# A change to a kernel

A Trainium2 kernel in raw Bass. Each change is traced through the code before it is run; then its result is given, and at the end why.

## The inputs

From the reference program:

~~~python
D_MODEL = 1024
BATCH = 1
SEQ = 128
DEPTH = 2
DEC_BATCH = 1
DEC_SEQ = 256
PAST_LEN = 128
GRID_W = 64
N_MOD = 6
EPS = 1e-6
POOL_WIDTH = 256
POOL_GROUPS = 4
POOL_GROUP_CH = POOL_WIDTH // POOL_GROUPS
POOL_WINDOWS = (2, 4, 8, 16)
SSD_WIDTH = 256
SSD_HEAD_DIM = 64
SSD_HEADS = SSD_WIDTH // SSD_HEAD_DIM
SSD_GROUPS = 2
SSD_STATE = 128
SSD_CONV = 5
SSD_CHUNK = 128
SSD_CONV_CH = SSD_WIDTH + 2 * SSD_GROUPS * SSD_STATE
ATT_HEADS = 4
ATT_HEAD_DIM = 64
ATT_QK = 2 * ATT_HEAD_DIM
ATT_V = 2 * ATT_HEAD_DIM
ATT_WIDTH = ATT_HEADS * ATT_V
Q_BLOCK = 128
ROPE_THETA = 10000.0
MIX_WIDTH = POOL_WIDTH + SSD_WIDTH + ATT_WIDTH
IN_COLS = POOL_WIDTH + SSD_WIDTH + SSD_CONV_CH + 2 * SSD_HEADS + 2 * ATT_HEADS * ATT_QK + ATT_HEADS * ATT_V
PEER_HEADS = 8
PEER_KEYS = 128
PEER_EXPERTS = PEER_KEYS * PEER_KEYS
PEER_TOPK = 16
PEER_QDIM = 256
PEER_HALF = PEER_QDIM // 2
PEER_BLOCK = 128
kernel_name = "hybrid_pool_ssd_diffattn_peer_dit_step"
~~~

The reference program's inputs, by name, type and shape:

~~~text
x_prompt: float32 [1, 128, 1024]
x_sample: float32 [1, 256, 1024]
cache_attn_k: float32 [1, 2, 128, 4, 128]
cache_attn_v: float32 [1, 2, 128, 4, 128]
state_ssd_fwd: float32 [1, 2, 4, 64, 128]
state_ssd_bwd: float32 [1, 2, 4, 64, 128]
c: float32 [1, 1024]
c_ctx: float32 [1024]
mod_w: float32 [2, 1024, 6144]
mod_b: float32 [2, 6144]
norm1_w: float32 [2, 1024]
norm2_w: float32 [2, 1024]
w_in: float32 [2, 1024, 2824]
pool_w: float32 [2, 4, 64, 64]
pool_scale: float32 [2, 256]
ssd_conv_w: float32 [2, 768, 5]
ssd_conv_b: float32 [2, 768]
ssd_A_log: float32 [2, 2, 4]
ssd_dt_bias: float32 [2, 2, 4]
ssd_D: float32 [2, 2, 4]
ssd_norm_w: float32 [2, 256]
attn_lambda: float32 [2, 4, 64]
attn_subln_w: float32 [2, 128]
w_out: float32 [2, 1024, 1024]
peer_wq: float32 [2, 1024, 2048]
peer_keys: float32 [2, 2, 8, 128, 128]
peer_u: float32 [2, 16384, 1024]
peer_v: float32 [2, 16384, 1024]
final_norm_w: float32 [1024]
~~~

## The kernel

This version passes the check below. Parts that the changes do not touch are left out, as marked.

~~~python
from contextlib import ExitStack
import numpy as np
import concourse.bass as bass
from concourse import mybir
ALU = mybir.AluOpType
ACT = mybir.ActivationFunctionType
F32 = mybir.dt.float32
U32 = mybir.dt.uint32
AX_X = mybir.AxisListType.X
P = 128
D = 1024
DB = D // P
DEPTH = 2
EPS = 1e-6
POOL_WINDOWS = (2, 4, 8, 16)
GRID_W = 64
SSD_HEADS = 4
CONV_BLOCKS = 6
TAPS = 5
ATT_HEADS = 4
ATT_SCALE = 64 ** -0.5
PEER_HEADS = 8
TOPK = 16
EXPERTS = 128 * 128
PICKS = PEER_HEADS * TOPK
CHUNK = 512
BANKS = 8
RING = 8
TURN = 16
PART = 8
NEG = -1e30
LOWEST = -3.0e38
STEPS = 2 * DEPTH
W_SLOTS = 2
MOD_ORDER = (2, 3, 0, 1, 4, 5, 8, 9, 6, 7, 10, 11)
MOD_SCALES = (2, 3, 8, 9)
MOD_AT = {"summed": (4,), "states": (5,), "scanned": (8,), ("head", 0): (9,), ("head", 1): (6,), ("head", 2): (7,),
          "late": (10, 11)}
W_IN = {"pz": (0, 512), "xb0": (512, 512), "xb1": (1024, 264), "q": (1288, 512), "k": (1800, 512), "v": (2312, 512)}
def shape_constants():
    j, i = np.arange(P)[:, None], np.arange(P)[None, :]
    parts = {
        "ident": (j == i).astype(np.float32),
        "tri": np.concatenate([(j <= i), (j >= i)], 1).astype(np.float32),
        "mask": np.concatenate([np.where(j <= i, 0.0, NEG), np.where(j >= i, 0.0, NEG)], 1),
        "ones": np.ones((P, P)),
        "iota": np.tile(np.arange(TOPK, dtype=np.float32), (P, 1)),
    }
    n = np.arange(2 * P)
    inv = 1.0 / (np.float32(10000.0) ** (np.arange(0, 32, 2, dtype=np.float32) / np.float32(32)))
    row = (n // GRID_W).astype(np.float32)[:, None] * inv.astype(np.float32)
    col = (n % GRID_W).astype(np.float32)[:, None] * inv.astype(np.float32)
    cos = np.concatenate([np.cos(row), np.cos(row), np.cos(col), np.cos(col)], 1)
    sin = np.concatenate([-np.sin(row), np.sin(row), -np.sin(col), np.sin(col)], 1)
    parts["cos"] = cos.reshape(2, P, 64).transpose(1, 0, 2).reshape(P, 128)
    parts["sin"] = sin.reshape(2, P, 64).transpose(1, 0, 2).reshape(P, 128)
    lam_init = [0.8 - 0.6 * float(np.exp(-0.3 * layer)) for layer in range(DEPTH)]
    parts["lam"] = np.tile(np.array([lam_init + [1.0 - x for x in lam_init]]), (P, 1))
    at, where = 0, {}
    for name, a in parts.items():
        where[name] = (at, a.shape[1])
# ... lines 62 to 73 left out
    def __init__(self, sems, known):
        self.sems, self.known, self.reached, self.total = sems, known, {}, {}
    def mark(self, name, *key, n=1):
        self.total[name] = self.total.get(name, 0) + n
        self.reached[name, *key] = self.total[name]
        return self.sems[name], n
    def after(self, name, *key):
        if not self.known:
            return self.sems[name], 1
        return self.sems[name], self.known[name, *key]
EVENTS = """consts_in x_in cond_in cond_ready par_in par_ready bias_in nw_in row_stored
# ... lines 85 to 88 left out
def build_pass(nc, io, where, known):
    jobs, events = known or ({}, {})
    stack = ExitStack()
    with stack:
        def sb(name, cols, dt=F32, rows=P):
            return stack.enter_context(nc.sbuf_tensor(name, [rows, cols], dt))
        sems = {n: stack.enter_context(nc.semaphore(n)) for n in EVENTS}
        for n in range(BANKS):
            sems["psum_full", n] = stack.enter_context(nc.semaphore(f"psum_full{n}"))
            sems["psum_taken", n] = stack.enter_context(nc.semaphore(f"psum_taken{n}"))
        w_landed = [stack.enter_context(nc.semaphore(f"w_landed{n}")) for n in range(W_SLOTS)]
        row_landed = [stack.enter_context(nc.semaphore(f"row_landed{n}")) for n in range(RING)]
        row_used = stack.enter_context(nc.semaphore("row_used"))
        row_go = stack.enter_context(nc.semaphore("row_go"))
        M = Marks(sems, events)
        mark, after = M.mark, M.after
# ... lines 105 to 111 left out
        rows = [sb(f"rows{n}", D) for n in range(RING)]
# ... lines 113 to 125 left out
        psum = [stack.enter_context(nc.psum_tensor(f"psum{n}", [P, CHUNK], F32)) for n in range(BANKS)]
        def c(name, a=0, n=None):
            at, size = where[name]
            return const[:, at + a:at + (size if n is None else a + n)]
        ident, ones = c("ident"), c("ones")
        tri = [c("tri", 0, P), c("tri", P, P)]
        mask = [c("mask", 0, P), c("mask", P, P)]
        def region(at, n):
            return work[:, at:at + n]
        qk = [region(t * 1024, 1024) for t in range(2)]
        catT = region(0, 2048).rearrange("p (b n) -> p b n", b=8)
        v_nat = [region(2048 + t * 512, 512) for t in range(2)]
        pz = [region(3072 + t * 512, 512) for t in range(2)]
        xraw = region(4096, 1560).rearrange("p (b n) -> p b n", b=6)
        decay = region(4096, 1024)
        conv = region(5656, 1536).rearrange("p (b n) -> p b n", b=6)
        nat = [region(7192 + t * 512, 512) for t in range(2)]
        qT = region(8216, 1024).rearrange("p (h n) -> p h n", h=4)
        kT = region(9240, 1536).rearrange("p (h n) -> p h n", h=4)
        hT = [region(10776, 2048).rearrange("p (b n) -> p b n", b=8),
              region(2048, 2048).rearrange("p (b n) -> p b n", b=8)]
        band = region(10776, 2048)
        prob = [[region(10776 + (2 * a + m) * 384, 384) for m in range(2)] for a in range(2)]
        wT = [region(12312 + a * 384, 384) for a in range(2)]
        k_cached, v_cached = region(13080, 512), region(13592, 512)
        rope_tmp = region(14104, 1024)
        mixed, xw, init_nat = region(14104, 512), region(14616, 512), region(15128, 512)
        enter0, enter1 = region(15640, 512), region(16152, 512)
        y_nat = [region(16664 + t * 256, 256) for t in range(2)]
        o_nat = region(17176, 512)
        pooledT = region(17688, 512).rearrange("p (b n) -> p b n", b=2)
        dta_rep = region(17176, 1024)
        pqT = region(4096, 4096).rearrange("p (b n) -> p b n", b=16)
        keys_nat, keysT = region(8216, 2048), region(10776, 2048)
        scores = region(12824, 2048)
        cand = region(14872, 2048)
        hot = [region(0, 2048), region(2048, 2048)]
        top_v = region(16920, 256)
        top_i = region(17176, 256).bitcast(U32)
        top_f = region(17432, 256)
        best_v = region(17688, 128)
        best_p = region(17816, 128).bitcast(U32)
        half_p = region(17944, 128).bitcast(U32)
        half_f = [region(18072, 128), small[:, 92:220]]
        dtraw = small[:, 0:16]
        ss = small[:, 16:20]
        rstd = small[:, 20:24]
        mx = [small[:, 24 + 2 * a:26 + 2 * a] for a in range(2)]
        sums = [small[:, 28 + 2 * a:30 + 2 * a] for a in range(2)]
        e_sum = small[:, 32:40]
        dot2 = small[:, 40:44]
        cumsum = small[:, 44:92]
        conv_w = par[:, 0:30].rearrange("p (b n) -> p b n", b=6)
        columns = par[:, 30:41]
        conv_b, y_w, pool_s, subln = par[:, 30:36], par[:, 36:38], par[:, 38:40], par[:, 40:41]
        dt_bias, a_log, d_skip = par[:, 42:50], par[:, 50:58], par[:, 58:66]
        d_sum, lam = par[:, 66:70], par[:, 70:71]
        subln_s = par[:, 71:72]
        pool_w = par[:, 72:200].rearrange("p (b n) -> p b n", b=2)
        lam_in = par[:, 200:456]
        dt = par[:, 456:472]
        dta = par[:, 472:488]
        dt_end = par[:, 488:504]
# ... lines 189 to 192 left out
        dt_u = sb("dt_u", 48)
        root, root_bits = sb("root", 8), sb("root_bits", 4, U32)
        def job(pe, *key):
            n = len(numbers)
            numbers[key] = n
            if n >= BANKS:
                pe.wait_ge(sems["psum_taken", n % BANKS], n // BANKS)
            return psum[n % BANKS]
        def number(key):
            return jobs.get(key, 0)
        def bank(*key):
            return psum[number(key) % BANKS]
        def made(*key):
            n = numbers.get(key, number(key))
            return sems["psum_full", n % BANKS], 1
        def full(*key):
            return sems["psum_full", number(key) % BANKS], number(key) // BANKS + 1
        def take(*key):
            took.append(key)
            return sems["psum_taken", number(key) % BANKS], 1
        def taken(*key):
            return sems["psum_taken", number(key) % BANKS], number(key) // BANKS + 1
        class Step:
            def __init__(self, k):
                self.k, self.layer, self.s = k, k // 2, 1 - k % 2
                self.first = k % 2 == 0
                self.lat = self.s == 0
                self.T = 2 - self.s
                self.X = 2 * self.s
                self.N = P * self.T
                self.NK = self.N + (P if self.lat else 0)
        steps = [Step(k) for k in range(STEPS)]
        chunks = []
        for st in steps:
            if st.first:
                chunks += [(("mod", st.layer, j), ("mod", st.layer, j)) for j in MOD_ORDER[:4]]
            k, last = st.k, st.T - 1
            chunks += [(("q", k), ("q", k, last)), (("k", k), ("k", k, last)), (("v", k), ("v", k, last)),
                       (("xb1", k), ("xb", k, 5)), (("xb0", k), ("xb", k, 3)), (("pz", k), ("pz", k, last))]
            if st.first:
                chunks += [(("mod", st.layer, j), ("mod", st.layer, j)) for j in MOD_ORDER[4:10]]
            chunks += [(("wo", k, cc), ("wo", k, last, cc)) for cc in range(2)]
            chunks += [(("wq", k, cc), ("pq", k, 4 * cc + 3)) for cc in range(4)]
            if st.first:
                chunks += [(("mod", st.layer, j), ("mod", st.layer, j)) for j in MOD_ORDER[10:]]
        chunk_no = {key: n for n, (key, _) in enumerate(chunks)}
        def chunk(*key):
            return wring[chunk_no[key] % W_SLOTS][:, :].rearrange("p (b n) -> p b n", b=DB)
        def chunk_landed(*key):
            n = chunk_no[key]
            return w_landed[n % W_SLOTS], 16 * (n // W_SLOTS + 1)
        passes = [(st.k, v, t) for st in steps for v in range(2) for t in range(st.T)]
        pass_base = {key: n * PICKS for n, key in enumerate(passes)}
        block = stack.enter_context(nc.Block())
        @block.sync
        def _(sp):
            def load(dst, src, name, *key):
                sp.dma_start(dst, src).then_inc(*mark(name, *key, n=16))
            def load_chunk(*key):
                n = chunk_no[key]
                if n >= W_SLOTS:
                    sp.wait_ge(*full(*chunks[n - W_SLOTS][1]))
                kind = key[0]
                if kind == "mod":
                    src, width = io["mod_w"][key[1], :, key[2] * CHUNK:(key[2] + 1) * CHUNK], CHUNK
                elif kind == "wo":
                    src, width = io["w_out"][key[1] // 2, :, key[2] * CHUNK:(key[2] + 1) * CHUNK], CHUNK
                elif kind == "wq":
                    src, width = io["peer_wq"][key[1] // 2, :, key[2] * CHUNK:(key[2] + 1) * CHUNK], CHUNK
                else:
                    at, width = W_IN[kind]
                    src = io["w_in"][key[1] // 2, :, at:at + width]
                sp.dma_start(chunk(*key)[:, :, 0:width], src.rearrange("(b p) n -> p b n", p=P))\
                  .then_inc(w_landed[n % W_SLOTS], 16)
            def load_params(layer):
                if layer:
                    last = steps[2 * layer - 1]
                    sp.wait_ge(*taken("pm", last.k, 1))
                    sp.wait_ge(*taken("oT", last.k, last.T - 1))
                def row(dst, src, n):
                    load(dst, src.rearrange("(a n) -> a n", a=1).broadcast_to([P, n]), "par_in", layer)
                load(conv_w, io["ssd_conv_w"][layer].rearrange("(b p) n -> p b n", p=P), "par_in", layer)
# ... lines 275 to 285 left out
            def store_row(layer, j):
                sp.wait_ge(*taken("mod", layer, j))
                sp.dma_start(io["mod_scratch"][layer, j // 2, :, (j % 2) * CHUNK:(j % 2 + 1) * CHUNK],
                             mod_row[0:2, :]).then_inc(*mark("row_stored", layer, j, n=16))
            def modulation(layer, order):
                for j in order:
                    n = MOD_ORDER.index(j)
                    before = (layer, MOD_ORDER[n - 1]) if n else (layer - 1, MOD_ORDER[-1])
                    load_chunk("mod", layer, j)
                    if n or layer:
                        sp.wait_ge(*full("mod", *before))
                    load(mod_bias[0:1, :], io["mod_b"][layer:layer + 1, j * CHUNK:(j + 1) * CHUNK], "bias_in", layer, j)
                    if j in MOD_SCALES:
                        w = io["norm1_w"] if j < 6 else io["norm2_w"]
                        i = MOD_SCALES.index(j)
                        if i or layer:
                            sp.wait_ge(*taken("mod", *((layer, MOD_SCALES[i - 1]) if i else (layer - 1, MOD_SCALES[-1]))))
                        load(mod_nw[0:2, :], w[layer:layer + 1, (j % 2) * CHUNK:(j % 2 + 1) * CHUNK]
                             .broadcast_to([2, CHUNK]), "nw_in", layer, j)
                    if j != order[0]:
                        store_row(*before)
            def mod_vector(dst, st, vec, name):
                sp.wait_ge(*after("row_stored", st.layer, 2 * vec + 1))
                load(dst[:, :], io["mod_scratch"][st.layer, vec, st.s:st.s + 1, :].broadcast_to([P, D]), name, st.k, vec)
            def norm1_vectors(st):
                if st.k:
                    sp.wait_ge(*after("h2", st.k - 1, steps[st.k - 1].T - 1))
                mod_vector(mod_a, st, 1, "mod_a")
                mod_vector(mod_b, st, 0, "mod_b")
            def other_vectors(st):
                if st.k:
                    sp.wait_ge(*after("x_mid", st.k - 1, steps[st.k - 1].T - 1))
                mod_vector(mod_g1, st, 2, "mod_g1")
                sp.wait_ge(*after("h1", st.k, st.T - 1))
                mod_vector(mod_a, st, 4, "mod_a")
                mod_vector(mod_b, st, 3, "mod_b")
            def gate2(st):
                if st.k >= 2:
                    sp.wait_ge(*after("x_new", st.k - 2, st.T - 1))
                mod_vector(mod_g2[st.s], st, 5, "mod_g2")
            load(const[:, :], io["const"], "consts_in")
            for s, src in enumerate((io["c"][0], io["c_ctx"])):
                load(par_rows[8 * s:8 * s + 8, :], src.rearrange("(b p) -> b p", p=P), "cond_in")
            for st in steps:
                k, layer = st.k, st.layer
                if st.first:
                    modulation(layer, MOD_ORDER[:4])
                    if k == 0:
                        load(x[2][:, :], io["x_prompt"][0], "x_in", 2)
                        for t in range(2):
                            load(x[t][:, :], io["x_sample"][0, t * P:(t + 1) * P, :], "x_in", t)
                    load_chunk("q", k)
                    store_row(layer, MOD_ORDER[3])
                    norm1_vectors(st)
                    load_params(layer)
                else:
                    load_chunk("q", k)
                load_chunk("k", k)
                if st.lat:
                    sp.wait_ge(*after("h1", k, st.T - 1))
                    load(k_cached, io["cache_attn_k"][0, layer].rearrange("n h d -> n (h d)"), "cache_in", layer)
                    load(v_cached, io["cache_attn_v"][0, layer].rearrange("n h d -> n (h d)"), "cache_in", layer)
                load_chunk("v", k)
                load_chunk("xb1", k)
                if not st.lat:
                    sp.wait_ge(*taken("k", k, 0))
                    sp.dma_start(io["new_k"][0, layer].rearrange("n h d -> n (h d)"), qk[0][:, 512:1024])\
                      .then_inc(*mark("newk", layer, n=16))
                load_chunk("xb0", k)
                load_chunk("pz", k)
                if not st.lat:
                    sp.wait_ge(*taken("v", k, 0))
                    sp.dma_start(io["new_v"][0, layer].rearrange("n h d -> n (h d)"), v_nat[0])\
                      .then_inc(*mark("newv", layer, n=16))
                sp.wait_ge(*full("pz", k, st.T - 1))
                load(band[:, 0:4 * st.T * st.N], io["band_lat" if st.lat else "band_ctx"], "band_in", k)
                if st.first:
                    modulation(layer, MOD_ORDER[4:10])
                if st.lat:
                    sp.wait_ge(*after("rope", k, 1))
                    for d, name in enumerate(("state_fwd", "state_bwd")):
                        load(init_nat[:, d * 256:(d + 1) * 256].rearrange("p (g n) -> p g n", g=2),
# ... lines 368 to 403 left out
        def _(pool):
            tables = [io["peer_u"], io["peer_v"]]
            half = TURN // 2
            for n, (k, which, t) in enumerate(passes):
# ... lines 408 to 410 left out
                with pool.Fori(0, PICKS // TURN) as turn:
                    for part in range(2):
# ... lines 413 to 415 left out
                        nc.gpsimd.tensor_copy(idx_now[:, part * half:(part + 1) * half],
                                              idx[:, bass.ds(turn * TURN + (col + part * half), half)])\
                            .then_inc(sems["picks_copied"], 1)
                        pool.wait_ge(sems["picks_copied"], turn * 2 + (n * 2 * (PICKS // TURN) + part + 1))
                        for r in range(half):
                            if r % 2 == 0:
# ... lines 422 to 428 left out
        def _(pe):
            mm, tr = nc.tensor.matmul, nc.tensor.transpose
            def modulation(layer, order):
                if layer == 0 and order[0] == MOD_ORDER[0]:
                    pe.wait_ge(*after("consts_in"))
                    pe.wait_ge(*after("cond_in"))
                    p = job(pe, "cond")
                    tr(p[:, 0:16], par_rows[0:16, :], ident[0:16, 0:16]).then_inc(*made("cond"))
                    pe.wait_ge(*taken("cond"))
                for j in order:
                    p = job(pe, "mod", layer, j)
                    pe.wait_ge(*chunk_landed("mod", layer, j))
                    w = chunk("mod", layer, j)
                    for b in range(DB):
                        mm(p[0:2, :], cond3[:, b, :], w[:, b, :], start=(b == 0), stop=False)
                    pe.wait_ge(*after("bias_in", layer, j))
                    mm(p[0:2, :], ones[0:1, 0:2], mod_bias[0:1, :], start=False, stop=True)\
                        .then_inc(*made("mod", layer, j))
            def modulate_at(st, point):
                if st.first:
                    modulation(st.layer, MOD_AT[point])
            def turn_h(st, which):
                name = ("hT1", "hT2")[which]
                for t in range(st.T):
                    pe.wait_ge(*after(("h1", "h2")[which], st.k, t))
                    for half in range(2):
                        p = job(pe, name, st.k, t, half)
                        for i in range(4):
                            b = 4 * half + i
                            ins = tr(p[:, i * P:(i + 1) * P], hn[st.X + t][:, b * P:(b + 1) * P], ident)
                        ins.then_inc(*made(name, st.k, t, half))
            def project(st, name, n, slot=0, key=None):
                k = st.k
                key = key or (name, k)
                pe.wait_ge(*chunk_landed(*key))
                w = chunk(*key)
                for t in range(st.T):
                    jk = (name, k, t)
                    p = job(pe, *jk)
                    for b in range(DB):
                        ins = mm(p[:, 0:n], hT[0][:, b, t * P:(t + 1) * P], w[:, b, slot:slot + n],
                                 start=(b == 0), stop=(b == DB - 1))
                    ins.then_inc(*made(*jk))
            def conv_project(st, blocks, key):
                pe.wait_ge(*chunk_landed(*key))
                w = chunk(*key)
                for i, bb in enumerate(blocks):
                    p = job(pe, "xb", st.k, bb)
                    for b in range(DB):
                        ins = mm(p[:, 0:st.N], w[:, b, i * P:(i + 1) * P], hT[0][:, b, 0:st.N],
                                 start=(b == 0), stop=(b == DB - 1))
                    ins.then_inc(*made("xb", st.k, bb))
            def dense(st):
# ... lines 482 to 503 left out
                for t in range(T):
                    if st.lat:
                        pe.wait_ge(*after("rope", k, t))
                    else:
                        pe.wait_ge(*taken("k", k, t))
# ... lines 509 to 536 left out
                modulate_at(st, "summed")
                pe.wait_ge(*after("conv", k))
                for t in range(T):
                    p = job(pe, "xbn", k, t)
# ... lines 541 to 550 left out
                for d in range(2):
                    t = d if st.lat else 0
                    pe.wait_ge(*after("xw", k, d))
                    for g in range(2):
                        o = d * 256 + g * P
# ... lines 556 to 600 left out
                def scores_of(t, h):
                    for m in range(2):
                        p = job(pe, "s", k, t, h, m)
                        mm(p[:, 0:st.NK], qT[64 * m:64 * m + 64, h, t * P:(t + 1) * P], kT[64 * m:64 * m + 64, h, 0:st.NK],
                           start=True, stop=True).then_inc(*made("s", k, t, h, m))
                scores_of(*heads[0])
                for i, (t, h) in enumerate(heads):
# ... lines 608 to 630 left out
                for cc in range(2):
                    pe.wait_ge(*chunk_landed("wo", k, cc))
                    for t in range(T):
                        p = job(pe, "wo", k, t, cc)
                        for b in range(DB):
                            ins = mm(p[:, :], catT[:, b, t * P:(t + 1) * P], chunk("wo", k, cc)[:, b, :],
                                     start=(b == 0), stop=(b == DB - 1))
                        ins.then_inc(*made("wo", k, t, cc))
                pe.wait_ge(*after("keys_in", k))
                for i in range(4):
# ... lines 641 to 656 left out
                for t in range(T):
                    for i in range(4):
                        p = job(pe, "ps", k, t, i)
                        for j in range(4):
                            b = 4 * i + j
                            key = (b % 2) * PEER_HEADS + b // 2
                            ins = mm(p[:, j * P:(j + 1) * P], pqT[:, b, t * P:(t + 1) * P], keysT[:, key * P:(key + 1) * P],
                                     start=True, stop=True)
                        ins.then_inc(*made("ps", k, t, i))
                modulate_at(st, "late")
            for st in steps:
                if st.first:
                    modulation(st.layer, MOD_ORDER[:4])
                dense(st)
        @block.scalar
        def _(act):
            A = nc.scalar.activation
            def take_row(layer, j):
                if j not in MOD_SCALES:
                    act.wait_ge(*full("mod", layer, j))
                    act.wait_ge(*after("row_stored", layer, MOD_ORDER[MOD_ORDER.index(j) - 1]))
                    A(mod_row[0:2, :], bank("mod", layer, j)[0:2, :], ACT.Copy).then_inc(*take("mod", layer, j))
            def modulation(layer):
                for j in MOD_ORDER[:4]:
                    take_row(layer, j)
                    yield ("mod", j)
            def modulate_at(st, point):
                if st.first:
                    for j in MOD_AT[point]:
                        take_row(st.layer, j)
            def carry(dst, src, *key, scale=1.0):
                act.wait_ge(*full(*key))
                A(dst, src, ACT.Copy, scale=scale).then_inc(*take(*key))
            def square(st, which):
                for t in range(st.T):
                    if which == 0:
                        if st.k < 2:
                            act.wait_ge(*after("x_in", 1))
                        else:
                            act.wait_ge(*after("x_new", st.k - 2, t))
                    else:
                        act.wait_ge(*after("x_mid", st.k, t))
                    A(hn[st.X + t][:, :], x[st.X + t][:, :], ACT.Square, accum_out=ss[:, t:t + 1])\
                        .then_inc(*mark("ss", st.k, which, t))
            def turn_h(st, which):
                name = ("hT1", "hT2")[which]
                for t in range(st.T):
                    for half in range(2):
                        carry(hT[which][:, 4 * half:4 * half + 4, t * P:(t + 1) * P],
                              bank(name, st.k, t, half)[:, :].rearrange("p (b n) -> p b n", b=4), name, st.k, t, half)
            def dense(st):
                k, T, N = st.k, st.T, st.N
                square(st, 0)
                yield "start"
                if st.first:
                    carry(columns, bank("par", st.layer)[:, 0:11], "par", st.layer)
                turn_h(st, 0)
                if k and st.lat:
                    act.wait_ge(*after("newv", st.layer))
                for name, where_to in (("q", 0), ("k", 512)):
                    for t in range(T):
                        carry(qk[t][:, where_to:where_to + 512], bank(name, k, t)[:, :], name, k, t)
# ... lines 719 to 726 left out
                if st.first:
                    act.wait_ge(*after("par_in", st.layer))
                    A(a_log, a_log, ACT.Exp).then_inc(*mark("par_ready", st.layer))
                    act.wait_ge(*after("par_lam", st.layer))
                    A(dot2[:, 0:2], dot2[:, 0:2], ACT.Exp).then_inc(*mark("lam", st.layer))
                yield "rope"
                act.wait_ge(*after("dt_abs", k))
                A(dt_u[:, 0:8 * T], dt_u[:, 0:8 * T], ACT.Exp, scale=-1.0).then_inc(*mark("dt_exp", k))
                act.wait_ge(*after("dt_sum", k))
                A(dt_u[:, 32:32 + 8 * T], dt_u[:, 16:16 + 8 * T], ACT.Ln).then_inc(*mark("dt_ln", k))
                act.wait_ge(*after("nacs", k))
                A(cumsum[:, 0:24 * T], cumsum[:, 0:24 * T], ACT.Exp).then_inc(*mark("decays", k))
                yield "dt"
# ... lines 740 to 748 left out
                if not st.lat:
                    act.wait_ge(*after("newk", st.layer))
                for pair in range(2):
                    carry(catT[:, pair, 0:N], bank("pm", k, pair)[:, 0:N], "pm", k, pair, scale=pool_s[:, pair:pair + 1])
                modulate_at(st, "summed")
                act.wait_ge(*after("conv_sum", k))
                A(conv[:, :, 0:N], conv[:, :, 0:N], ACT.Silu).then_inc(*mark("conv", k))
                for t in range(T):
                    A(pz[t][:, 256:512], pz[t][:, 256:512], ACT.Silu).then_inc(*mark("silu_z", k, t))
# ... lines 758 to 765 left out
                for t in range(T):
                    for d in range(2):
                        act.wait_ge(*full("seg", k, t, d))
                        if d == 0 and t:
                            act.wait_ge(*after("M", k, t - 1))
                        for h in range(4):
                            o = (4 * d + h) * P
# ... lines 773 to 777 left out
                for t in range(T):
                    for b in range(2):
                        act.wait_ge(*full("yT", k, t))
                        ins = A(catT[:, 2 + b, t * P:(t + 1) * P], bank("yT", k, t)[:, b * P:(b + 1) * P], ACT.Copy,
                                scale=y_w[:, b:b + 1])
# ... lines 783 to 785 left out
                def exps(i):
                    t, h = heads[i]
                    act.wait_ge(*after("mx", k, t, h))
                    for m in range(2):
                        A(prob[i % 2][m][:, 0:st.NK], bank("s", k, t, h, m)[:, 0:st.NK], ACT.Exp,
                          bias=mx[i % 2][:, m:m + 1], scale=ATT_SCALE,
                          accum_out=sums[i % 2][:, m:m + 1]).then_inc(*take("s", k, t, h, m))
                exps(0)
                for i, (t, h) in enumerate(heads):
# ... lines 795 to 797 left out
                    if h == 0 and t:
                        act.wait_ge(*full("oT", k, t - 1))
                    carry(o_nat[:, h * P:(h + 1) * P], bank("o", k, t, h)[:, 0:P], "o", k, t, h)
                    if t == 0 and h < ATT_HEADS - 1:
                        modulate_at(st, ("head", h))
                    if h == ATT_HEADS - 1:
                        act.wait_ge(*full("oT", k, t))
                        A(catT[:, 4:8, t * P:(t + 1) * P], bank("oT", k, t)[:, :].rearrange("p (b n) -> p b n", b=4),
                          ACT.Copy, scale=subln_s).then_inc(*take("oT", k, t))
# ... lines 807 to 815 left out
                for t in range(T):
                    for i in range(4):
                        if t and i == 0:
                            act.wait_ge(*after("picked", k, t - 1))
                        carry(scores[:, i * 512:(i + 1) * 512], bank("ps", k, t, i)[:, :], "ps", k, t, i)
                    yield ("ps", t)
                    act.wait_ge(*after("topk_diff", k, t))
                    A(best_v, best_v, ACT.Exp).then_inc(*mark("topk_exp", k, t))
                    yield ("exp", t)
                modulate_at(st, "late")
            def gelu(k, t):
                at = (steps[k].X + t) * PICKS
                act.wait_ge(*after("act_done", k, t))
                A(dots[:, at:at + PICKS], dots[:, at:at + PICKS], ACT.Gelu_apprx_tanh).then_inc(*mark("gelu", k, t))
            act.wait_ge(*full("cond"))
            A(cond[:, :], bank("cond")[:, 0:16], ACT.Silu).then_inc(*take("cond"))
            run_beside(steps, modulation, dense, lambda k, kind, t, span: gelu(k, t) if kind == 2 else None, False)
        @block.vector
        def _(dve):
            V = nc.vector
            done = [0]
            def d(ins):
                done[0] += 1
                ins.then_inc(sems["v_step"], 1)
            def settle():
                dve.wait_ge(sems["v_step"], done[0])
# ... lines 842 to 862 left out
            def take_row(layer, j):
                if j in MOD_SCALES:
                    dve.wait_ge(*full("mod", layer, j))
                    dve.wait_ge(*after("nw_in", layer, j))
                    n = MOD_ORDER.index(j)
                    if n or layer:
                        dve.wait_ge(*after("row_stored", *((layer, MOD_ORDER[n - 1]) if n else (layer - 1, MOD_ORDER[-1]))))
                    V.scalar_tensor_tensor(mod_row[0:2, :], bank("mod", layer, j)[0:2, :], 1.0, mod_nw[0:2, :],
                                           ALU.add, ALU.mult).then_inc(*take("mod", layer, j))
            def modulation(layer):
                for j in MOD_ORDER[:4]:
                    take_row(layer, j)
                    yield ("mod", j)
            def modulate_at(st, point):
                if st.first:
                    for j in MOD_AT[point]:
                        take_row(st.layer, j)
            def modulate(st, which):
                name = ("h1", "h2")[which]
                for t in range(st.T):
                    dve.wait_ge(*after("ss", st.k, which, t))
                    inverse_rms(rstd[:, t:t + 1], ss[:, t:t + 1], D)
                    h = hn[st.X + t][:, :]
                    dve.wait_ge(*after("mod_a", st.k, 4 if which else 1))
                    d(V.scalar_tensor_tensor(h, x[st.X + t][:, :], rstd[:, t:t + 1], mod_a[:, :], ALU.mult, ALU.mult))
                    settle()
                    dve.wait_ge(*after("mod_b", st.k, 3 if which else 0))
                    V.tensor_tensor(h, h, mod_b[:, :], ALU.add).then_inc(*mark(name, st.k, t))
            def rounds(values, n, width, top, index, t, at):
                for r in range(2):
                    for b in range(n):
                        d(V.max(top[:, b * TOPK + 8 * r:b * TOPK + 8 * r + 8], values[:, b * width:(b + 1) * width]))
                    settle()
                    for b in range(n):
                        d(V.max_index(index[:, b * TOPK + 8 * r:b * TOPK + 8 * r + 8],
                                      top[:, b * TOPK + 8 * r:b * TOPK + 8 * r + 8], values[:, b * width:(b + 1) * width]))
                    settle()
                    if r == 0:
                        for b in range(n):
                            d(V.match_replace(values[:, b * width:(b + 1) * width], top[:, b * TOPK:b * TOPK + 8],
                                              values[:, b * width:(b + 1) * width], LOWEST))
                        settle()
                    yield ("choose", t, at + r)
            def choose(st, t):
                k = st.k
                for i in range(4):
                    dve.wait_ge(*taken("ps", k, t, i))
                yield from rounds(scores, 2 * PEER_HEADS, P, top_v, top_i, t, 0)
                d(V.tensor_copy(top_f, top_i))
                tv = top_v.rearrange("p (h m a) -> p h m a", h=PEER_HEADS, m=2)
                d(V.tensor_tensor(cand.rearrange("p (h a b) -> p h a b", h=PEER_HEADS, a=TOPK),
                                  tv[:, :, 0, :].unsqueeze(3).broadcast_to([P, PEER_HEADS, TOPK, TOPK]),
                                  tv[:, :, 1, :].unsqueeze(2).broadcast_to([P, PEER_HEADS, TOPK, TOPK]), ALU.add))
                settle()
                yield from rounds(cand, PEER_HEADS, TOPK * TOPK, best_v, best_p, t, 2)
                d(V.tensor_single_scalar(half_p, best_p, 4, ALU.logical_shift_right))
                settle()
                d(V.tensor_copy(half_f[0], half_p))
                settle()
                d(V.tensor_single_scalar(half_p, best_p, 15, ALU.bitwise_and))
                settle()
                d(V.tensor_copy(half_f[1], half_p))
                settle()
                tf = top_f.rearrange("p (h m a) -> p h m a", h=PEER_HEADS, m=2)
                wide = [P, PEER_HEADS, TOPK, TOPK]
                for m in range(2):
                    hm = hot[m].rearrange("p (h k a) -> p h k a", h=PEER_HEADS, k=TOPK)
                    rank = half_f[m].rearrange("p (h k) -> p h k", h=PEER_HEADS).unsqueeze(3).broadcast_to(wide)
                    iota = c("iota").unsqueeze(1).unsqueeze(1).broadcast_to(wide)
                    d(V.tensor_tensor(hm, rank, iota, ALU.is_equal))
                    yield ("choose", t, 4 + m)
                settle()
                for m in range(2):
                    hm = hot[m].rearrange("p (h k a) -> p h k a", h=PEER_HEADS, k=TOPK)
                    d(V.tensor_tensor(hm, hm, tf[:, :, m, :].unsqueeze(2).broadcast_to(wide), ALU.mult))
                settle()
                yield ("choose", t, 6)
                for m in range(2):
                    d(V.tensor_reduce(half_f[m], hot[m].rearrange("p (q a) -> p q a", a=TOPK), AX_X, ALU.add))
                settle()
                at = (st.X + t) * PICKS
                d(V.tensor_scalar(half_f[0], half_f[0], float(P), float(st.layer * EXPERTS), ALU.mult, ALU.add))
                settle()
                d(V.tensor_tensor(idx[:, at:at + PICKS], half_f[0], half_f[1], ALU.add))
# ... lines 947 to 962 left out
            def dense(st):
# ... lines 964 to 976 left out
                if st.lat:
                    for t in range(T):
# ... lines 979 to 989 left out
                        settle()
                        V.tensor_tensor(qk[t], qk[t], rope_tmp, ALU.add).then_inc(*mark("rope", k, t))
                        dve.wait_ge(*after("rope", k, t))
                if st.first:
                    dve.wait_ge(*taken("par", st.layer))
# ... lines 995 to 1005 left out
                dv, tmp = dt[:, 0:n], dt_tmp[:, 0:n]
                dve.wait_ge(*taken("dt", k, T - 1))
                d(V.tensor_tensor(dv.rearrange("p (t h) -> p t h", h=8), dtraw[:, 0:n].rearrange("p (t h) -> p t h", h=8),
                                  dt_bias.unsqueeze(1).broadcast_to([P, T, 8]), ALU.add))
                settle()
                d(V.tensor_scalar(u, dv, -1.0, None, ALU.mult))
                settle()
                V.tensor_tensor(u, u, dv, ALU.max).then_inc(*mark("dt_abs", k))
                dve.wait_ge(*after("dt_exp", k))
                V.tensor_scalar(w1, u, 1.0, None, ALU.add).then_inc(*mark("dt_sum", k))
# ... lines 1016 to 1032 left out
                V.tensor_tensor(dta[:, 0:n].rearrange("p (t h) -> p t h", h=8), dv.rearrange("p (t h) -> p t h", h=8),
                                a_log.unsqueeze(1).broadcast_to([P, T, 8]), ALU.mult).then_inc(*mark("dta", k))
                dve.wait_ge(*full("cum", k))
                cp = bank("cum", k)[:, 0:24 * T].rearrange("p (t n) -> p t n", t=T)
# ... lines 1037 to 1040 left out
                d(V.tensor_scalar(ne, cs[:, :, 0:8], -1.0, None, ALU.mult))
                V.tensor_tensor(cs[:, :, 16:24], cs[:, :, 8:16], cs[:, :, 0:8], ALU.subtract).then_inc(*mark("nacs", k))
                dve.wait_ge(*after("decays", k))
                d(V.tensor_tensor(dt_tmp[:, 0:n].rearrange("p (t n) -> p t n", t=T), dv.rearrange("p (t n) -> p t n", t=T),
# ... lines 1045 to 1061 left out
                for s in range(2):
                    t = s if st.lat else 0
                    dve.wait_ge(*taken("xbn", k, t))
                    V.tensor_tensor(xw[:, s * 256:(s + 1) * 256].rearrange("p (h n) -> p h n", h=4),
                                    nat[t][:, 0:256].rearrange("p (h n) -> p h n", h=4),
                                    dt_tmp[:, 8 * t + 4 * s:8 * t + 4 * s + 4].unsqueeze(2).broadcast_to([P, 4, 64]),
                                    ALU.mult).then_inc(*mark("xw", k, s))
                if st.lat:
                    dve.wait_ge(*taken("init", k))
# ... lines 1071 to 1079 left out
                for t in range(T):
                    if t:
                        dve.wait_ge(*full("seg", k, t - 1, 1))
                    V.tensor_copy(dta_rep.rearrange("p (h n) -> p h n", h=8),
                                  dta[:, 8 * t:8 * t + 8].unsqueeze(2).broadcast_to([P, 8, P])).then_inc(*mark("rep", k, t))
                    yield ("decay", t)
                    for s in range(2):
# ... lines 1087 to 1130 left out
                def row_max(i):
                    t, h = heads[i]
                    for m in range(2):
                        dve.wait_ge(*full("s", k, t, h, m))
                        d(V.reduce_max(mx[i % 2][:, m:m + 1], bank("s", k, t, h, m)[:, 0:st.NK], AX_X))
                    settle()
                    V.tensor_scalar(mx[i % 2], mx[i % 2], -ATT_SCALE, None, ALU.mult).then_inc(*mark("mx", k, t, h))
# ... lines 1138 to 1168 left out
                for cc in range(2):
                    for t in range(T):
                        tmp = mixed if (cc * T + t) % 2 == 0 else xw
                        g = mod_g1[:, cc * CHUNK:(cc + 1) * CHUNK]
                        xt = x[st.X + t][:, cc * CHUNK:(cc + 1) * CHUNK]
                        dve.wait_ge(*full("wo", k, t, cc))
                        V.tensor_tensor(tmp, bank("wo", k, t, cc)[:, :], g, ALU.mult).then_inc(*take("wo", k, t, cc))
                        dve.wait_ge(*taken("wo", k, t, cc))
                        if cc:
                            V.tensor_tensor(xt, xt, tmp, ALU.add).then_inc(*mark("x_mid", k, t))
# ... lines 1179 to 1187 left out
            def gather(k, which, t, part):
# ... lines 1189 to 1209 left out
                else:
# ... lines 1211 to 1223 left out
                    if hi == PICKS // PART:
                        dve.wait_ge(row_used, RING + base + PICKS)
                        d(V.tensor_tensor(acc[0][:, :], acc[0][:, :], acc[1][:, :], ALU.add))
                        settle()
# ... lines 1228 to 1230 left out
                        V.tensor_tensor(x[n][:, :], x[n][:, :], acc[0][:, :], ALU.add).then_inc(*mark("x_new", k, t))
                        dve.wait_ge(*after("x_new", k, t))
                        if st.layer == DEPTH - 1:
                            d(V.tensor_tensor_reduce(acc[0][:, :], x[n][:, :], x[n][:, :], 1.0, 0.0, ALU.mult, ALU.add,
                                                     ss[:, 3:4]))
                            settle()
                            inverse_rms(rstd[:, 3:4], ss[:, 3:4], D)
                            dve.wait_ge(*after("fw_in", k))
                            V.scalar_tensor_tensor(x[n][:, :], x[n][:, :], rstd[:, 3:4], hn[st.X][:, :],
                                                   ALU.mult, ALU.mult).then_inc(*mark("y_ready", k, t))
            dots_base, n = {}, 0
            for st in steps:
                for t in range(st.T):
                    dots_base[st.k, t] = n
                    n += PICKS // PART
            dve.sem_inc(row_used, RING)
            dve.wait_ge(*after("consts_in"))
            run_beside(steps, modulation, dense, gather, True)
    assert sorted(map(str, took)) == sorted(map(str, numbers)), "each psum job is taken once"
    return numbers, M.reached
def pauses_of(st):
    names = []
    if st.first and st.k:
        names += [(("mod", j), True, 0.5) for j in MOD_ORDER[:4]]
    names += [("start", True, 0), ("h1", False, 6), ("rope", True, 1), ("dt", True, 3), ("conv", True, 1), ("xw", True, 0)]
    for t in range(st.T):
        names += [(("decay", t), False, 0.5), (("seg", t), True, 0.5)]
    names += [("y", True, 0.5)]
    for i in range(st.T * ATT_HEADS):
        names += [(("head", i), False, 1)]
        if i % 2 == 1:
            names += [(("att", i), True, 0)]
    names += [("wo", False, 2), ("mid", True, 0), (("ps", 0), True, 6)]
    for t in range(st.T):
        if t:
            names += [(("ps", t), True, 0)]
        names += [(("choose", t, i), False, 0.25) for i in range(8)]
        names += [(("exp", t), True, 0)]
    return names
def gather_plan(steps, k):
    st = steps[k - 1]
    turns = PICKS // PART
    todo = [(0, t, (i, i + 1)) for t in range(st.T) for i in range(turns)]
    todo += [(2, t, None) for t in range(st.T)]
    todo += [(1, t, (i, i + 1)) for t in range(st.T) for i in range(turns)]
    plan, done = {}, 0
    names = pauses_of(steps[k]) if k < len(steps) else []
    whole = sum(w for _, _, w in names)
    so_far = 0.0
    for name, common, weight in names:
        so_far += weight
        here = plan.setdefault(name, [])
        while todo and done < int(len(todo_all(st)) * so_far / whole):
            if todo[0][0] == 2 and not common:
                break
            here.append(todo.pop(0))
            done += 1
    plan[None] = todo
    for name in plan:
        plan[name] = joined(plan[name])
    return plan
def todo_all(st):
    return range(2 * st.T * (PICKS // PART) + st.T)
def joined(parts):
    out = []
    for kind, t, span in parts:
        if span and out and out[-1][0] == kind and out[-1][1] == t:
            out[-1] = (kind, t, (out[-1][2][0], span[1]))
        else:
            out.append((kind, t, span))
    return out
# ... lines 1302 to 1304 left out
        def beside(name):
            for kind, t, span in plan.get(name, []):
                gather(k - 1, kind, t, span)
# ... lines 1308 to 1320 left out
INPUTS = ["x_prompt", "x_sample", "cache_attn_k", "cache_attn_v", "state_ssd_fwd", "state_ssd_bwd", "c", "c_ctx",
# ... lines 1322 to 1324 left out
OUTPUTS = {"y_prompt": (1, 128, 1024), "y_sample": (1, 256, 1024), "new_k": (1, DEPTH, 128, 4, 128),
           "new_v": (1, DEPTH, 128, 4, 128), "new_f": (1, DEPTH, 4, 64, 128), "new_b": (1, DEPTH, 4, 64, 128)}
def declare(nc, arrays):
    io = {name: nc.dram_tensor(name + "_in", a.shape, F32, kind="ExternalInput").ap() for name, a in arrays.items()}
    for name, shape in OUTPUTS.items():
        io[name] = nc.dram_tensor(name + "_out", shape, F32, kind="ExternalOutput").ap()
    io["mod_scratch"] = nc.dram_tensor("mod_scratch", (DEPTH, 6, 2, D), F32, kind="Internal").ap()
    io["state_fwd"], io["state_bwd"] = io["state_ssd_fwd"], io["state_ssd_bwd"]
    for name in ("peer_u", "peer_v"):
        io[name] = io[name].rearrange("l e d -> (l e) d")
    return io
def kernel(**inputs):
    import concourse.bacc as bacc
    from concourse.bass_utils import run_bass_kernel_spmd
    where, const, band_lat, band_ctx = shape_constants()
    arrays = {name: np.ascontiguousarray(inputs[name]) for name in INPUTS}
    arrays |= {"const": const, "band_lat": band_lat, "band_ctx": band_ctx}
    known = None
    for _ in range(2):
        nc = bacc.Bacc("TRN2", target_bir_lowering=False, num_devices=1)
        known = build_pass(nc, declare(nc, arrays), where, known)
    r = run_bass_kernel_spmd(nc, [{name + "_in": a for name, a in arrays.items()}], core_ids=[0]).results[0]
    return tuple(r[name + "_out"] for name in OUTPUTS)
~~~

## The check

Each version is built for the chip and then run in the instruction-level simulator with its race detector on. The run must end, and the outputs must be finite and agree with the reference within bounds. A version can fail by a data race, a semaphore race, a deadlock, NaN or inf, wrong values, a read of memory that it has not written, or a refusal by the build. The simulator fills memory that was never written with NaN and refuses most reads of bytes that still belong to an earlier tile.

## Change 1, to the kernel above

~~~diff
--- before.py
+++ after.py
@@ -214,7 +214,7 @@
             return sems["psum_taken", number(key) % BANKS], number(key) // BANKS + 1
         class Step:
             def __init__(self, k):
-                self.k, self.layer, self.s = k, k // 2, 1 - k % 2
+                self.k, self.layer, self.s = k, k // 2, k % 2
                 self.first = k % 2 == 0
                 self.lat = self.s == 0
                 self.T = 2 - self.s
@@ -331,9 +331,9 @@
                 if st.first:
                     modulation(layer, MOD_ORDER[:4])
                     if k == 0:
-                        load(x[2][:, :], io["x_prompt"][0], "x_in", 2)
                         for t in range(2):
                             load(x[t][:, :], io["x_sample"][0, t * P:(t + 1) * P, :], "x_in", t)
+                        load(x[2][:, :], io["x_prompt"][0], "x_in", 2)
                     load_chunk("q", k)
                     store_row(layer, MOD_ORDER[3])
                     norm1_vectors(st)
@@ -691,7 +691,7 @@
                 for t in range(st.T):
                     if which == 0:
                         if st.k < 2:
-                            act.wait_ge(*after("x_in", 1))
+                            act.wait_ge(*after("x_in", 2))
                         else:
                             act.wait_ge(*after("x_new", st.k - 2, t))
                     else:
~~~

### Trace

1. The hunks.
 - Hunk 1: `self.s` becomes `k % 2`. This moves `lat`, `T`, `X`, `N` and `NK` for every step. Chunk lists, `passes`, bank numbers and all `if st.first` / `if st.lat` combinations follow.
 - Hunk 2: the `x_in` loads on SP are now x[0], x[1], x[2].
 - Hunk 3: `square` for k < 2 waits on `after("x_in", 2)` instead of 1.

2. Hunk 1 in numbers.
 - Before: k=0 (s=1, T=1, X=2, ctx), k=1 (s=0, T=2, X=0, lat), k=2 ctx, k=3 lat. `first` steps were ctx.
 - Now: k=0 lat (T=2, X=0, N=256, NK=384), k=1 ctx (T=1, X=2), k=2 lat, k=3 ctx. `first` and `lat` now coincide, which never happened before.

3. Hunks 2 and 3. Marks total 16, 32, 48 for x[0], x[1], x[2]. The wait is for 48. The Trainium skill's DMA page warns that DMAs sharing a semaphore may fill an intermediate count out of order; 48 is the full total, so every load has landed. `modulate` reads x only after `ss`. Closed by `act.wait_ge(*after("x_in", 2))`.

4. Buffer reuse between steps with the new parity. `square` waits `x_new` of k-2, with the same s and T. `gate2` uses k-2 likewise. `norm1_vectors` uses `steps[st.k - 1].T - 1`, and `load_params(1)` uses `steps[1]` with its own T. These index correctly. k_cached (13080..14104) overlaps `scores` (12824..14872) of the previous step, but its load waits `h1` of k, issued by DVE after the prior `choose`. No fault found there.

5. Are the output-store waits still backward in time? ACT has `if k and st.lat: act.wait_ge(*after("newv", st.layer))`.
 - Before: k=1 waited for layer 0, stored in step 0; k=3 waited for layer 1, stored in step 2.
 - Now: k=2 is lat, layer 1. The mark `newv`, 1 is made by SP under `if not st.lat`, so in step k=3. The totals are 16 for layer 0 and 32 for layer 1, so ACT at k=2 waits for 32.
 - That store waits `taken("v", k, 0)` with k=3, behind projections of step 3. PE there needs hT[0] of k=3, which is carried by `turn_h` on ACT, after the blocked wait.
 The cycle is closed: ACT(k=2) → SP newv(k=3) → v(3) → ACT. It hangs on every schedule, if the run gets that far.

6. Does step 0 itself finish? SP order at k=0, now first and lat: `if st.first: modulation(layer, MOD_ORDER[4:10])`, then `if st.lat: sp.wait_ge(*after("rope", k, 1))` and the init_nat loads. The order list is (4, 5, 8, 9, 6, 7).
 - j=5: bias wait `full("mod", 0, 4)`, which PE makes at "summed".
 - j=8: waits mod 5, at "states".
 - j=9: waits mod 8, at "scanned".
 - j=6: waits mod 9, which PE makes at ("head", 0).
 - j=7: waits mod 6, at ("head", 1).
 SP therefore cannot issue the init_nat loads before PE has reached the attention heads.

7. Can PE reach the heads without the initial states? DVE at lat has `dve.wait_ge(*taken("init", k))`, before its `rep` mark, its decay pauses and its `row_max`. The `init` PSUM job's operand lines are left out, but the loads into init_nat on SP are its printed source. Attention exponentials on ACT wait `mx`, which DVE marks in `row_max` after the init wait. PE jobs for the scan (`seg`) use `dta_rep`, marked `rep` after that wait too. So head work depends on init, init depends on SP, and SP depends on mod 9 at head 0. Placement of PE's ("head", 0) call is in the left-out part of `dense`; the ACT side takes it after `carry(o_nat...)` for head 0, which needs DVE.

8. Could a bypass exist, with mod 9 computed by PE ahead of init? Its place in `MOD_AT` is head 0, after "scanned", and PE is in order. The `scanned` point follows the scan, which needs DVE's results after init. In the old order the lat steps were never `first`, so `modulation` never stood in front of the init loads. The hang in step 0 is therefore very likely, and that of step 5 stands regardless of hidden lines.

9. Could a race be met before it? In step 0 no previous step holds `work`. The band load waits `full("pz", k, st.T - 1)`, after hT[0]'s last reading projection. The cache and init regions are fresh. mod_row, mod_bias and mod_nw keep their chained waits. The build assert compares `took` with `numbers`, both driven by the same `steps`; every `after` key exists in the second pass. No build refusal appears.

10. Weighing. The first hang is in step 0: SP blocks on a modulation row that PE makes only at the heads, while the initial state load queued behind it feeds the scan. Even if that were avoided, ACT at k=2 waits on the layer 1 `newv` store of step 3, a certain cycle. No race or wrong value precedes them in the printed lines. The forecast is a deadlock.

Verdict before the run: it deadlocks (chance of passing: 2 in 100).

### Result

The version deadlocked.

~~~text
DeadlockException: Deadlock detected!
simulate(): machine quiescent with 16 timeline(s) still parked — deadlock:
  Core 0: PE waits for SP, SP waits for PE.
  The program has branches, so an instruction said to be still to come may never run.
  Core 0: PE is stuck at I-2178 (Matmult, kernel.py:548): init_in (Sem114) is 0 and must be >= 32. SP I-153 (DMACopy, kernel.py:250) would add 16, but comes 13 instructions after I-127, where SP is stuck; 3 more instructions would add to it.
  Core 0: SP is stuck at I-127 (DMACopy, kernel.py:250): psum_full1 (Sem166) is 5 and must be >= 6. PE I-2200 (Matmult, kernel.py:445) would add 1, but comes 18 instructions after I-2178, where PE is stuck; 45 more instructions would add to it.
  Core 0
~~~

## Trying a fix

Steps 6 and 7 found it: PE's `init_in` >= 32 needs SP loads queued behind `modulation`; SP's `psum_full1` >= 6 is likely mod 8's bias wait for mod 5. The message is cut. Loads must precede rows; step 5's `newv` wait must name the earlier layer.

~~~diff
--- before.py
+++ after.py
@@ -360,9 +360,11 @@
                 sp.wait_ge(*full("pz", k, st.T - 1))
                 load(band[:, 0:4 * st.T * st.N], io["band_lat" if st.lat else "band_ctx"], "band_in", k)
-                if st.first:
-                    modulation(layer, MOD_ORDER[4:10])
+                def states_then_rows():
+                    yield from enumerate(("state_fwd", "state_bwd"))
+                    if st.first:
+                        modulation(layer, MOD_ORDER[4:10])
                 if st.lat:
                     sp.wait_ge(*after("rope", k, 1))
-                    for d, name in enumerate(("state_fwd", "state_bwd")):
+                    for d, name in states_then_rows():
                         load(init_nat[:, d * 256:(d + 1) * 256].rearrange("p (g n) -> p g n", g=2),
                              io[name][0, layer].rearrange("(g h) p n -> (h p) g n", g=2), "init_in", layer)
@@ -713,5 +715,5 @@
                 turn_h(st, 0)
                 if k and st.lat:
-                    act.wait_ge(*after("newv", st.layer))
+                    act.wait_ge(*after("newv", st.layer - 1))
                 for name, where_to in (("q", 0), ("k", 512)):
                     for t in range(T):
~~~

SP now issues both state loads after `rope` and only then the six modulation rows, with chunk order and counts kept. `rope` needs none of those rows. ACT at k=2 waits for `newv` of layer 0, whose store belongs to step 1, so both cycles open. The risk is in left-out lines: another store wait or guard under `st.lat` or `st.first` may still assume the old order, and the first hang would have hidden it. Chance of passing: 50 in 100.

The patched version passed the check.

The run confirms that the two edits together pass the check, with the new step order kept; the patched version was not run on a chip. The patch cures the order of requests on SP and the wait for a `newv` store of a later step, but no run tested the second hunk alone. It gives up issuing mod 4 and mod 5 ahead of `rope` and the state loads, which the PE order would allow. The try marks as likely which row blocked SP. The message bears it out: from the bias load of row 8, which waits for row 5, to the first state load there are 13 instructions on SP.

## Why change 1 failed

The deciding rule is in the code: each queue runs in order, so a wait holds back every later request on it, and a load that the awaited engine needs before it can give the awaited signal has to stand in front of that wait. Before the change, the `first` steps were context steps, so the rows and the state loads never stood in the same step on SP.

The second rule is that a wait keyed by layer has to name a mark that can be made without any work that the waiting engine does only after the wait. Before the change, the context step of each layer came first, so `newv` of `st.layer` did.

A chip would hang too. The Trainium skill's DMA page puts a DMA's semaphore wait on the issuing sequencer, and its hangs page lists unsatisfiable semaphore waits as a cause.

The trace in hindsight. The forecast of a deadlock was right. Steps 6 and 7 decided it: modulation before the state loads on SP, with the scan needing those loads.

Step 10 is false in "a modulation row that PE makes only at the heads": the blocking increment is 18 PE instructions after the `init_in` wait, and belongs to row 5 at "states". Rows needed from the heads would block only later. Step 4 is false in "k_cached (13080..14104)": it ends at 13592; 14104 ends `v_cached`.

Step 7 inferred the init dependency around left-out PE lines; the message confirms it directly on PE. Step 7 is false in "the ACT side takes it" if that means row 9: 9 is in `MOD_SCALES`, so ACT's `take_row` skips it and DVE takes it.

Step 5's second cycle follows from the code, but the failing run stopped before it. The patched version removes it together with the first one, so no run showed it alone.

To carry over. When a change reorders steps so that two conditional branches coincide for the first time, walk each in-order queue through the combined branch and check that no wait stands before a load that the awaited engine needs before it can signal. Check also that a wait keyed by layer still names a mark whose making does not depend on work behind that wait.
